# A change to a kernel

A Trainium2 kernel in raw Bass. Each change is traced through the code before it is run; then its result is given, and at the end why.

## The inputs

From the reference program:

~~~python
D_MODEL = 1024
BATCH = 1
SEQ = 256
DEPTH = 2
MLA_HEADS = 8
MLA_NOPE = 64
MLA_ROPE = 32
MLA_V = 64
Q_LORA = 384
KV_LORA = 256
DSA_HEADS = 8
DSA_HEAD_DIM = 64
IDX_HEADS = 8
IDX_DIM = 32
TOPK_MAX = 256
D_FF = 2816
N_EXPERTS = 8
TOP_K = 2
D_FF_EXPERT = 3584
ROPE_THETA = 10000.0
Q_BLOCK = 128
NORM_EPS = 1e-5
MAX_POS_OFFSET = 1024
ALPHA = (2 * DEPTH) ** 0.25
BETA = (8 * DEPTH) ** -0.25
N_DENSE = (DEPTH + 1) // 2
N_MOE = DEPTH // 2
IN_SIZES = (
    Q_LORA,
    KV_LORA,
    MLA_ROPE,
    DSA_HEADS * DSA_HEAD_DIM,
    DSA_HEADS * DSA_HEAD_DIM,
    DSA_HEADS * DSA_HEAD_DIM,
    IDX_HEADS * IDX_DIM,
    IDX_DIM,
    IDX_HEADS,
    2 * D_MODEL,
)
D_IN = sum(IN_SIZES)
kernel_name = "hybrid_mla_dsa_deepnorm_moe"
_drawn_inputs = setup_inputs
def setup_inputs(seed: int = 0) -> dict:
    key = jax.random.key(seed)
    ks = jax.random.split(key, 24)
    def nrm(k, shape, fan_in, s=1.0):
        return jax.random.normal(k, shape, jnp.float32) * (s * fan_in ** -0.5)
    def gain(k, shape):
        return 1.0 + 0.01 * jax.random.normal(k, shape, jnp.float32)
    x = jax.random.normal(ks[0], (BATCH, SEQ, D_MODEL), jnp.float32)
    offset = jax.random.randint(ks[1], (BATCH, 1), 0, MAX_POS_OFFSET, dtype=jnp.int32)
    positions = offset + jnp.arange(SEQ, dtype=jnp.int32)[None, :]
    return {
        "x": x,
        "positions": positions,
        "w_in": nrm(ks[2], (DEPTH, D_MODEL, D_IN), D_MODEL),
        "mla_q_norm": gain(ks[3], (DEPTH, Q_LORA)),
        "w_uq": nrm(ks[4], (DEPTH, Q_LORA, MLA_HEADS * (MLA_NOPE + MLA_ROPE)), Q_LORA),
        "mla_kv_norm": gain(ks[5], (DEPTH, KV_LORA)),
        "w_ukv": nrm(ks[6], (DEPTH, KV_LORA, MLA_HEADS * (MLA_NOPE + MLA_V)), KV_LORA),
        "w_o_mla": nrm(ks[7], (DEPTH, MLA_HEADS * MLA_V, D_MODEL), MLA_HEADS * MLA_V, BETA),
        "w_o_dsa": nrm(ks[8], (DEPTH, DSA_HEADS * DSA_HEAD_DIM, D_MODEL), DSA_HEADS * DSA_HEAD_DIM, BETA),
        "w_out": nrm(ks[9], (DEPTH, D_MODEL, D_MODEL), D_MODEL, BETA),
        "ln1_g": gain(ks[10], (DEPTH, D_MODEL)),
        "ln1_b": 0.01 * jax.random.normal(ks[11], (DEPTH, D_MODEL), jnp.float32),
        "ln2_g": gain(ks[12], (DEPTH, D_MODEL)),
        "ln2_b": 0.01 * jax.random.normal(ks[13], (DEPTH, D_MODEL), jnp.float32),
        "dense_w1": nrm(ks[14], (N_DENSE, D_MODEL, D_FF), D_MODEL),
        "dense_w3": nrm(ks[15], (N_DENSE, D_MODEL, D_FF), D_MODEL),
        "dense_w2": nrm(ks[16], (N_DENSE, D_FF, D_MODEL), D_FF, BETA),
        "moe_router": nrm(ks[17], (N_MOE, D_MODEL, N_EXPERTS), D_MODEL),
        "moe_w1": nrm(ks[18], (N_MOE, N_EXPERTS, D_MODEL, D_FF_EXPERT), D_MODEL),
        "moe_w3": nrm(ks[19], (N_MOE, N_EXPERTS, D_MODEL, D_FF_EXPERT), D_MODEL),
        "moe_w2": nrm(ks[20], (N_MOE, N_EXPERTS, D_FF_EXPERT, D_MODEL), D_FF_EXPERT, BETA),
    }
def setup_inputs(seed=0):
    import zlib
    import numpy as np
    out = dict(_drawn_inputs(seed))
    spreads = {}
    factors = {'mla_q_norm': 8.0, 'mla_kv_norm': 8.0, 'ln1_g': 2.971, 'ln2_g': 2.952, 'ln2_b': 3.467}
    for name, (base, spread) in spreads.items():
        noise = np.random.default_rng([zlib.crc32(name.encode()), seed]).standard_normal(out[name].shape)
        drawn = base * np.exp(spread * noise) if base else spread * noise
        out[name] = __import__('jax').numpy.asarray(drawn.astype(out[name].dtype))
    for name, factor in factors.items():
        out[name] = (out[name] * factor).astype(out[name].dtype)
    return out
~~~

## The kernel

This version passes the check below. Parts that the changes do not touch are left out, as marked.

~~~python
from contextlib import ExitStack
import concourse.bass as bass
from concourse import mybir
ALU = mybir.AluOpType
ACT = mybir.ActivationFunctionType
F32 = mybir.dt.float32
F32R = mybir.dt.float32r
I32 = mybir.dt.int32
AX_X = mybir.AxisListType.X
P = 128
D = 1024
SEQ = 256
T = SEQ // P
DEPTH = 2
KD = D // P
HEADS = 8
NOPE, ROPE, VDIM = 64, 32, 64
QK = NOPE + ROPE
Q_LORA, KV_LORA = 384, 256
DH = 64
IDX_HEADS, IDX_DIM = 8, 32
N_SEL = min(256, SEQ // 4)
D_FF = 2816
EXPERTS = 8
D_FFE = 3584
EPS = 1e-5
ALPHA = (2 * DEPTH) ** 0.25
THETA = 10000.0
C_Q = 0
C_KV = C_Q + Q_LORA
C_KR = C_KV + KV_LORA
C_DQ = C_KR + ROPE
C_DK = C_DQ + HEADS * DH
C_DV = C_DK + HEADS * DH
C_IQ = C_DV + HEADS * DH
C_IK = C_IQ + IDX_HEADS * IDX_DIM
C_IW = C_IK + IDX_DIM
C_GA = C_IW + IDX_HEADS
C_GB = C_GA + D
D_IN = C_GB + D
W = 512
STARTS = sorted(range(0, D_IN, W), key=lambda c: not c <= C_IQ < c + W)
CHUNKS = [(c, min(W, D_IN - c)) for c in STARTS]
NCH = len(CHUNKS)
assert STARTS[0] + W >= C_GA
def chunks_to(col):
    return 1 + sum(c < col for c in STARTS[1:])
DENSE = [(0, D_FF % W)] + [(c, W) for c in range(D_FF % W, D_FF, W)]
NG = D_FFE // W
CAP = P
MASKED = -1e30
TAKEN = -3e38
FLOOR = -3.2e38
SCATTER = ((2, 3), (1, 4))
CREDIT = 1
UNUSED = 3e38
ROUND = 1.5 * 2 ** 23
TWO_PI = 6.283185307179586
HALF_PI = TWO_PI / 4
PI_F = 3.1415925
RQ = ROPE // 2
RD = DH // 2
NF = RQ + RD
UNIT = 4 * W
RAW = 7
SPLIT = 3
HEAD, REST = 0, 1
DG = len(DENSE)
PER_DENSE = 6 * DG
def ffn_units(groups):
    units = []
    for g in range(groups):
        units += [("w1", g, 0), ("w1", g, 1), ("w3", g, 0), ("w3", g, 1)]
        if g:
            units += [("w2", g - 1, 0), ("w2", g - 1, 1)]
    return units + [("w2", groups - 1, 0), ("w2", groups - 1, 1)]
def mixer_units(l):
    return ([("in", l, c, k) for c in range(NCH) for k in range(2)] + [("uq", l, 0), ("uq", l, 1), ("ukv", l)]
            + [(w, l, h) for h in range(2) for w in ("oa", "ob")] + [("out", l, h, k) for k in range(2) for h in range(2)])
MIXER = len(mixer_units(0))
LAYER = MIXER + PER_DENSE
STREAM = mixer_units(0) + ffn_units(DG) + mixer_units(1)
JOB = ffn_units(NG)
# ... lines 84 to 91 stand in the diff
    def short(v):
        return float((np.float32(v).view(np.uint32) & np.uint32(0xFFFFC000)).view(np.float32))
    hi = short(TWO_PI)
    mid = short(TWO_PI - hi)
    return hi, mid, TWO_PI - hi - mid
def build(nc, a, out):
    ctx = ExitStack()
    with ctx:
        def sb(name, shape, dt=F32):
            return ctx.enter_context(nc.sbuf_tensor(name, shape, dt))
        def sem(name):
            return ctx.enter_context(nc.semaphore(name))
        where = [(nc.sbuf_base + 63) // 64 * 64]
        def region(size):
            where[0] += size
            return where[0] - size
        def put(name, shape, at, dt=F32):
            return nc.alloc_sbuf_tensor_at(name, shape, dt, offset=at)
        def fixed(name, shape, dt=F32):
            size = 4
            for n in shape[1:]:
                size *= n
            return put(name, shape, region((size + 31) // 32 * 32), dt)
        raw = fixed("raw", [P, RAW, UNIT])
        split = fixed("split", [P, SPLIT, 2, UNIT], F32R)
        x = fixed("x", [P, T, D])
        r_xT = region(2 * KD * SEQ * 4)
        xT = put("xT", [P, 2, KD, SEQ], r_xT, F32R)
        qm = put("qm", [P, T, HEADS * QK], r_xT)
        r_proj = region(T * D_IN * 4)
        proj = put("proj", [P, T, D_IN], r_proj)
        r_att = region((2 * 5 * SEQ + 2 * W) * 4)
        cT = put("cT", [P, 2, 5, SEQ], r_att, F32R)
        ropeA = put("ropeA", [P, W], r_att + 2 * 5 * SEQ * 4)
        ropeB = put("ropeB", [P, W], r_att + (2 * 5 * SEQ + W) * 4)
        NSM, NPT = 4, 3
        sm = put("sm", [P, NSM, 384], r_att)
        pT = put("pT", [P, NPT, 384], r_att + NSM * 384 * 4)
        junk = put("junk", [P, Q_LORA], r_att)
        trig = put("trig", [P, T, 2 * NF], r_att + 4096)
        turns = put("turns", [P, T, 2 * NF], r_att + 5120)
        invf = put("invf", [P, NF], r_att + 6144)
        posi = put("posi", [P, T], r_att + 6400, I32)
        posf = put("posf", [P, T], r_att + 6432)
        r_km = region(T * HEADS * QK * 4)
        km = put("km", [P, T, HEADS * QK], r_km)
        r_vm = region(T * HEADS * VDIM * 4)
        vm = put("vm", [P, T, HEADS * VDIM], r_vm)
        r_qT = region(HEADS * SEQ * 4)
        r_kT = region(HEADS * SEQ * 4)
# ... lines 142 to 152 stand in the diff
        causal = fixed("causal", [P, T, SEQ])
        select = fixed("select", [P, T, SEQ])
        score = fixed("score", [P, T, SEQ])
        o_tok = [[proj[:, t, C_DQ + m * W:C_DQ + (m + 1) * W] for t in range(T)] for m in range(2)]
        silu = put("silu", [P, T, W], r_proj)
        hid = put("hid", [P, T, W], r_proj + 4096)
        hT = put("hT", [P, 2, 4, SEQ], r_proj + 8192, F32R)
        xeT = put("xeT", [P, 2, KD, CAP], r_proj + 16384, F32R)
        y = put("y", [P, T, D], r_proj + 24576)
        hT_odd = put("hT_odd", [P, 2, 4, SEQ], r_proj + 16384, F32R)
        oe = put("oe", [P, D], r_xT)
        xs = [put("x_head", [P, T, D], r_qT, F32R), put("x_rest", [P, T, D], r_dT, F32R)]
        pick = put("pick", [P, T, CAP], r_km, F32R)
        comb_at = put("comb_at", [P, T, CAP], r_km + 1024)
        combT = put("combT", [P, SEQ], r_km + 2048)
        slot_no = put("slot_no", [P, 2 * CAP], r_km + 3072)
        before = put("before", [P, P], r_km + 4096)
        ones = put("ones", [P, P], r_km + 4608)
        wr = put("wr", [P, KD * EXPERTS], r_km + 5120)
        wrs = put("wrs", [P, 2, KD * EXPERTS], r_km + 5376, F32R)
        logitsT = put("logitsT", [EXPERTS, SEQ], r_vm + 1024)
        small = put("small", [P, 192], r_vm)
        rt = small[:, 0:160].rearrange("p (t n) -> p t n", t=T)
        r_list, r_top, r_keys = rt[:, :, 0:16], rt[:, :, 16:24], rt[:, :, 24:32]
        r_sel, r_exp, r_comb, r_pos = (rt[:, :, 32 + 8 * i:40 + 8 * i] for i in range(4))
        r_one = rt[:, :, 72:76]
        cur = small[:, 160:164]
        ident = fixed("ident", [P, P])
        rope32 = fixed("rope32", [P, T, 2, ROPE])
        rope64 = fixed("rope64", [P, T, 2, DH])
        gcol = fixed("gcol", [P, DEPTH, 5])
        expo = fixed("expo", [P, 1])
        stat = fixed("stat", [P, T, 2, 6])
        mv = fixed("mv", [P, T, 2])
        rstd = fixed("rstd", [P, T, 2])
        rms = fixed("rms", [P, T, 4])
        top8 = fixed("top8", [P, T, 8])
        mx = fixed("mx", [P, 16, T])
        den = fixed("den", [P, 16, T])
        rden = fixed("rden", [P, T, HEADS])
        flags = fixed("flags", [1, 64])
        jobs = fixed("jobs", [1, 32], I32)
        assert where[0] <= nc.sbuf_usable_end
        bank = [ctx.enter_context(nc.psum_tensor(f"bank{i}", [P, W], F32)) for i in range(8)]
        landed = [sem(f"landed{i}") for i in range(RAW)]
        xs_head, xs_rest = sem("x_head"), sem("x_rest_on_tokens")
        landed_early = [sem(f"landed_early{i}") for i in range(len(EARLY))]
        heads_made, rests_made = sem("unit_heads_made"), sem("unit_rests_made")
        x_in, small_in, router_in, lnp_in, out_done = (sem(n) for n in ("x_in", "small_in", "router_in", "lnp_in", "out_done"))
        half_mm, w2_tile, ya_mm, w1_half, w3_half = (sem(n) for n in ("first_halves_mm", "w2_first_tile_mm", "mla_branch_mm", "w1_first_half_mm", "w3_first_half_mm"))
        c_rest, o_rest, m_rest, x_rest, h_rest, gat_rest, wr_ready = (
            sem(n) for n in ("latents_rest", "heads_rest", "merged_rest", "x_rest", "hidden_rest", "gathered_rest", "router_split"))
        consts = sem("consts_ready")
        sin_in, trig_done, tables = sem("sin_in_ready"), sem("trig_done"), sem("rope_tables_ready")
        proj_mm, proj_ev = sem("proj_mm"), sem("proj_evacuated")
        idx_roped, dsa_roped, kr_roped, qm_roped = (sem(n) for n in ("idx_roped", "dsa_roped", "kr_roped", "qm_roped"))
        idx_tr, idx_ev, dots_mm, relu_ev, scored, selected = (
            sem(n) for n in ("idx_turned", "idx_evacuated", "dots_mm", "relu_ready", "head_scored", "keys_selected"))
        sq_done, ms_ready, rms_ready, lat_norm, c_tr, c_ev = (
            sem(n) for n in ("squares_summed", "mean_square_ready", "rms_ready", "latents_normed", "latents_turned", "latents_evacuated"))
        uq_mm, uq_ev, ukv_mm, ukv_ev, kr_put = (sem(n) for n in ("uq_mm", "uq_evacuated", "ukv_mm", "ukv_evacuated", "key_rope_placed"))
        dsa_tr, dsa_ev, mq_tr, mq_ev, mk_tr, mk_ev = (
            sem(n) for n in ("dsa_turned", "dsa_evacuated", "mla_q_turned", "mla_q_evacuated", "mla_k_turned", "mla_k_evacuated"))
        qk_mm, row_max, probs, p_tr, p_ev, pv_mm, o_ev = (
            sem(n) for n in ("qk_mm", "row_max_ready", "probs_ready", "probs_turned", "probs_evacuated", "pv_mm", "heads_normed"))
        o_tr, oT_ev, y_mm, merged, m_tr, m_ev, out_mm = (
            sem(n) for n in ("heads_turned", "heads_evacuated", "branches_mm", "merged", "merged_turned", "merged_evacuated", "out_mm"))
        ln_var, ln_rstd, ln_done, x_tr, x_ev = (sem(n) for n in ("ln_variance", "ln_rstd", "ln_done", "x_turned", "x_evacuated"))
        w1_mm, w3_mm, silu_ev, hid_ev, h_tr, h_ev, w2_mm = (
            sem(n) for n in ("w1_mm", "w3_mm", "silu_ready", "hidden_ready", "hidden_turned", "hidden_evacuated", "w2_mm"))
        route_mm, logits_ev, logits_tr, chosen, exp_done, pos_mm, placed, routed = (
            sem(n) for n in ("router_mm", "logits_evacuated", "logits_turned", "experts_chosen", "router_exp_done", "positions_mm", "places_ready", "routed"))
        slot_ids, cur_put, pick_put, comb_put = (sem(n) for n in ("slot_ids_ready", "expert_column_ready", "pick_ready", "combine_ready"))
        gat_mm, gat_ev, comb_tr, comb_ev, oe_ev, sc_mm, y_add = (
            sem(n) for n in ("gather_mm", "gather_evacuated", "combine_turned", "combine_evacuated", "expert_out_ready", "scatter_mm", "y_added"))
        pool_passed = sem("pool_passed_wait")
        dve_step, act_step, pool_step = sem("dve_step"), sem("act_step"), sem("pool_step")
        def number(unit):
            return STREAM.index(unit)
        def used_up(unit):
            kind = unit[0]
            if kind in ("w1", "w3"):
                full, half = (w1_mm, w1_half) if kind == "w1" else (w3_mm, w3_half)
                return (full, T * (unit[1] + 1)) if unit[2] else (half, unit[1] + 1)
            if kind == "w2":
                return w2_mm, 2 * unit[1] + unit[2] + 1
            l = unit[1]
            if kind == "in":
                return (proj_mm, T * NCH * l + T * (unit[2] + 1)) if unit[3] else (half_mm, HALVES * l + unit[2] + 1)
            if kind == "out":
                return (out_mm, 4 * l + 2 * (unit[2] + 1)) if unit[3] else (half_mm, HALVES * l + NCH + unit[2] + 1)
            if kind == "uq":
                return uq_mm, 4 * l + 2 * (unit[2] + 1)
            if kind == "ukv":
                return ukv_mm, 4 * (l + 1)
            return (ya_mm, 2 * l + unit[2] + 1) if kind == "oa" else (y_mm, 4 * l + 2 * (unit[2] + 1))
        def job_used_up(j, m):
            kind, g, half = JOB[m]
            past = 0 if m >= 0 else NG
            if kind == "w2":
                return w2_mm, 2 * NG * j + (2 * (DG - past) + 2 * g + half + 1)
            if half:
                return (w1_mm if kind == "w1" else w3_mm), NG * j + (T * DG - past + g + 1)
            return (w1_half if kind == "w1" else w3_half), NG * j + (DG - past + g + 1)
        def by_k(w, c, n, k0, k):
            return w[k0 * P:(k0 + k) * P, c:c + n].rearrange("(k p) n -> p k n", p=P)
        def source(unit):
            kind = unit[0]
            if kind == "in":
                c, n = CHUNKS[unit[2]]
                return by_k(a["w_in"][unit[1]], c, n, 4 * unit[3], 4), 4, n
            if kind == "out":
                return by_k(a["w_out"][unit[1]], unit[2] * W, W, 4 * unit[3], 4), 4, W
            if kind == "uq":
                return by_k(a["w_uq"][unit[1]], unit[2] * 384, 384, 0, 3), 3, 384
            if kind == "ukv":
                return by_k(a["w_ukv"][unit[1]], 0, 2 * W, 0, 2), 2, 2 * W
            if kind in ("oa", "ob"):
                return by_k(a[{"oa": "w_o_mla", "ob": "w_o_dsa"}[kind]][unit[1]], unit[2] * W, W, 0, 4), 4, W
            c, n = DENSE[unit[1]]
            if kind == "w2":
                return by_k(a["dense_w2"][0], unit[2] * W, W, c // P, n // P), n // P, W
            return by_k(a["dense_" + kind][0], c, n, 4 * unit[2], 4), 4, n
        def shape_of(n):
            return source(STREAM[n])[1:] if n < FIRST else (4, W)
        def as_weights(view, k, n):
# ... lines 279 to 286 stand in the diff
            k, cols = shape_of(n)
            act.wait_ge(landed[n % RAW], 16 * (n // RAW + 1))
            if n >= SPLIT:
                act.wait_ge(*used_up(STREAM[n - SPLIT]))
            act.copy(split[:, n % SPLIT, HEAD, 0:k * cols], raw[:, n % RAW, 0:k * cols]).then_inc(heads_made, 1)
        def make_rest(dve, n):
            k, cols = shape_of(n)
            dve.wait_ge(heads_made, n + 1)
            dve.tensor_tensor(split[:, n % SPLIT, REST, 0:k * cols], raw[:, n % RAW, 0:k * cols],
                              split[:, n % SPLIT, HEAD, 0:k * cols].bitcast(F32), ALU.subtract).then_inc(rests_made, 1)
        def job_head(act, j, m):
# ... lines 298 to 306 stand in the diff
            n = FIRST + m
            dve.wait_ge(heads_made, PER_JOB * j + (n + 1))
            dve.tensor_tensor(split[:, n % SPLIT, REST, :], landing(n, j)[:, :],
                              split[:, n % SPLIT, HEAD, :].bitcast(F32), ALU.subtract).then_inc(rests_made, 1)
        block = ctx.enter_context(nc.Block())
        def crowded_experts(eng, body):
            eng.wait_ge(routed, 1)
            many = eng.value_load(jobs[0:1, 2 * EXPERTS:2 * EXPERTS + 1], min_val=0, max_val=4)
            with eng.If(many > 0):
                with eng.Fori(0, EXPERTS) as e:
                    crowded = eng.value_load(jobs[0:1, bass.ds(e, 1)], min_val=0, max_val=1)
                    with eng.If(crowded > 0):
                        rank = eng.value_load(jobs[0:1, bass.ds(e + EXPERTS, 1)], min_val=0, max_val=4)
                        body(rank + EXPERTS, e)
            return many
        def all_jobs(eng, job):
            job(0, True)
            with eng.Fori(1, EXPERTS) as e:
                job(e, False)
            return crowded_experts(eng, lambda j, e: job(j, False))
        @block.sync
        def _(sp):
            sp.dma_start(x[:, :, :], a["x"][0].rearrange("(t p) d -> p t d", p=P)).then_inc(x_in, 16)
            for n, unit in enumerate(STREAM):
                if n >= RAW:
# ... lines 332 to 338 stand in the diff
                    w = a["moe_" + kind][0][e]
                    src = by_k(w, half * W, W, 4 * g, 4) if kind == "w2" else by_k(w, g * W, W, 4 * half, 4)
                    if is_early(n, j):
# ... lines 342 to 349 stand in the diff
                expert_stream(e, e)
            crowded_experts(sp, expert_stream)
            for t in range(T):
                sp.wait_ge(ln_done, T * (2 * DEPTH - 1) + t + 1)
                sp.dma_start(out[0, t * P:(t + 1) * P, :], x[:, t, :]).then_inc(out_done, 16)
            sp.wait_ge(out_done, T * 16)
        def slot_constants(pool):
            pool.wait_ge(merged, 4 * DEPTH)
            pool.memset(r_list[:, :, EXPERTS:16], UNUSED).then_inc(slot_ids, 1)
            pool.memset(ones[:, :], 1.0).then_inc(slot_ids, 1)
            pool.wait_ge(slot_ids, 2)
            pool.affine_select(out=before[:, :], in_=ones[:, :], compare_op=ALU.is_gt, fill=0.0,
                               base=0, pattern=[[1, P]], channel_multiplier=-1).then_inc(slot_ids, 1)
            pool.iota(slot_no[:, :], pattern=[[1, 2 * CAP]], base=0, channel_multiplier=0,
                      allow_small_or_imprecise_dtypes=True).then_inc(slot_ids, 1)
            pool.wait_ge(slot_ids, 4)
        def pool_experts(pool):
            pool.wait_ge(placed, 1)
            def one_hots(j, e, half):
                ids = slot_no[:, half * CAP:(half + 1) * CAP]
                pool.wait_ge(comb_put, j + CREDIT)
                pool.tensor_copy(cur[:, 0:2], r_pos[:, :, bass.ds(e, 1)].rearrange("p t n -> p (t n)"))
                pool.tensor_copy(cur[:, 2:4], r_comb[:, :, bass.ds(e, 1)].rearrange("p t n -> p (t n)")).then_inc(cur_put, 1)
                pool.wait_ge(cur_put, j + 1)
                pool.wait_ge(gat_mm, 2 * j + CREDIT)
                pool.sem_inc(pool_passed, 1)
                for t in range(T):
                    ins = pool.tensor_scalar(pick[:, t, :], ids, cur[:, t:t + 1], None, ALU.is_equal)
                ins.then_inc(pick_put, 1)
                pool.wait_ge(pick_put, j + 1)
                pool.wait_ge(comb_tr, j + CREDIT)
                for t in range(T):
                    ins = pool.tensor_tensor(comb_at[:, t, :], pick[:, t, :].bitcast(F32), cur[:, 2 + t:3 + t].to_broadcast([P, CAP]), ALU.mult)
                ins.then_inc(comb_put, 1)
            pool.sem_inc(comb_put, CREDIT)
            with pool.Fori(0, EXPERTS) as e:
                one_hots(e, e, 0)
            crowded_experts(pool, lambda j, e: one_hots(j, e, 1))
        @block.gpsimd
        def _(pool):
            n = [0]
            def step(ins):
                n[0] += 1
                ins.then_inc(pool_step, 1)
                pool.wait_ge(pool_step, n[0])
            step(pool.memset(ident[:, :], 0.0))
            step(pool.memset(causal[:, :, :], 0.0))
            step(pool.memset(expo[:, :], -0.5))
            step(pool.affine_select(out=ident[:, :], in_=ident[:, :], compare_op=ALU.not_equal, fill=1.0,
                                    base=0, pattern=[[-1, P]], channel_multiplier=1))
            for t in range(T):
                step(pool.affine_select(out=causal[:, t, :], in_=causal[:, t, :], compare_op=ALU.is_ge, fill=MASKED,
                                        base=t * P, pattern=[[-1, SEQ]], channel_multiplier=1))
            pool.sem_inc(consts, 1)
            for l in range(DEPTH):
                for t in range(T):
                    k = T * l + t + 1
                    pool.wait_ge(ms_ready, k)
                    pool.tensor_tensor(rms[:, t, 2:4], rms[:, t, 0:2], expo[:, :].to_broadcast([P, 2]), ALU.pow).then_inc(rms_ready, 1)
                if l == 1:
                    slot_constants(pool)
                for s in range(2):
                    if l == 1 and s == 1:
                        pool_experts(pool)
                    for t in range(T):
                        k = T * (2 * l + s) + t + 1
                        pool.wait_ge(ln_var, k)
                        pool.tensor_tensor(rstd[:, t, 1:2], rstd[:, t, 0:1], expo[:, :], ALU.pow).then_inc(ln_rstd, 1)
        def load_ln(act, l, s):
            g, b = (("ln1_g", "ln1_b"), ("ln2_g", "ln2_b"))[s]
            if s == 0:
                act.wait_ge(y_mm, 4 * (l + 1))
            else:
                act.wait_ge(ln_done, T * (2 * l + 1))
            act.dma_start(lnp[:, 0, :], a[g][l:l + 1, :].partition_broadcast(P)).then_inc(lnp_in, 16)
            act.dma_start(lnp[:, 1, :], a[b][l:l + 1, :].partition_broadcast(P)).then_inc(lnp_in, 16)
        def blocks(b, k):
            return b[:, 0:k * P].rearrange("p (k s) -> p k s", k=k)
        def hT_of(g):
            return hT_odd if g % 2 else hT
        def slots_of(g):
            return slice(g % 2 * CAP, (g % 2 + 1) * CAP)
        def act_dense(act):
            def silus(g):
                n = DENSE[g][1]
                for t in range(T):
                    k = T * g + t
                    act.wait_ge(w1_mm, k + 1)
                    if g:
                        act.wait_ge(hid_ev, k - 1)
                    act.activation(silu[:, t, 0:n], bank[2 * t][:, 0:n], ACT.Silu).then_inc(silu_ev, 1)
            def turned(g):
                k = DENSE[g][1] // P
                for t in range(T):
                    act.wait_ge(h_tr, T * g + t + 1)
                    act.copy(hT_of(g)[:, HEAD, 0:k, t * P:(t + 1) * P], blocks(bank[2 * t], k)).then_inc(h_ev, 1)
            for m, (kind, g, half) in enumerate(ffn_units(DG)):
                if (kind, half) == ("w1", 1):
                    silus(g)
                if (kind, half) == ("w2", 0) and g + 1 < DG:
                    turned(g + 1)
                if (kind, g, half) == ("w3", 0, 1):
                    turned(0)
                if m < PER_DENSE - 1:
                    make_head(act, MIXER + m + SPLIT)
        def router_weights(act):
            act.wait_ge(slot_ids, 4)
            act.dma_start(wr[:, :].rearrange("p (k e) -> p k e", k=KD), a["moe_router"][0].rearrange("(k p) e -> p k e", p=P)).then_inc(router_in, 16)
            act.wait_ge(router_in, 16)
            act.copy(wrs[:, HEAD, :], wr[:, :]).then_inc(wr_ready, 1)
        def act_experts(act):
            for t in range(T):
                act.wait_ge(ln_done, T * 2 * DEPTH - 2 * T + t + 1)
                act.copy(xs[HEAD][:, t, :], x[:, t, :]).then_inc(xs_head, 1)
            act.wait_ge(chosen, 1)
            act.activation(r_exp, r_exp, ACT.Exp).then_inc(exp_done, 1)
            def expert_out(j, h):
                act.wait_ge(w2_mm, 2 * NG * j + (2 * (DG + NG) - 1 + h))
                act.wait_ge(sc_mm, 4 * j + CREDIT)
                act.copy(oe[:, h * W:(h + 1) * W], bank[4 + h][:, :]).then_inc(oe_ev, 1)
            def job(j, is_first):
                def turned(g):
                    act.wait_ge(h_tr, NG * j + (T * DG + g + 1))
                    act.copy(hT[:, HEAD, :, slots_of(g)], blocks(bank[6], 4)).then_inc(h_ev, 1)
                if not is_first:
                    for h in range(2):
                        job_head(act, j, h)
                        expert_out(j - 1, h)
                for h in range(2):
                    act.wait_ge(gat_mm, 2 * j + (h + 1 + CREDIT))
                    act.copy(xeT[:, HEAD, 4 * h:4 * h + 4, :], blocks(bank[6 + h], 4)).then_inc(gat_ev, 1)
                if not is_first:
# ... lines 482 to 495 stand in the diff
                        act.wait_ge(comb_tr, j + (1 + CREDIT))
                        act.wait_ge(sc_mm, 4 * j + CREDIT)
                        act.copy(combT[:, :], bank[7][:, 0:SEQ]).then_inc(comb_ev, 1)
            act.sem_inc(comb_ev, CREDIT)
            act.sem_inc(oe_ev, CREDIT)
            extra = all_jobs(act, job)
            for h in range(2):
                expert_out(extra + (EXPERTS - 1), h)
        @block.scalar
        def _(act):
            act.dma_start(posi[:, :], a["positions"].rearrange("o (t p) -> p (o t)", p=P), allow_slow_non_contiguous=True).then_inc(small_in, 16)
            act.dma_start(invf[:, :], a["inv_freq"].partition_broadcast(P)).then_inc(small_in, 16)
            for l in range(DEPTH):
                act.dma_start(gcol[:, l, 0:3], a["mla_q_norm"][l].rearrange("(k p) -> p k", p=P), allow_slow_non_contiguous=True).then_inc(small_in, 16)
                act.dma_start(gcol[:, l, 3:5], a["mla_kv_norm"][l].rearrange("(k p) -> p k", p=P), allow_slow_non_contiguous=True).then_inc(small_in, 16)
            def turned_x(k, between):
                for t in range(T):
                    for h in range(2):
                        n = 2 * t + h
                        act.wait_ge(x_tr, 4 * k + n + 1)
                        act.copy(xT[:, HEAD, 4 * h:4 * h + 4, t * P:(t + 1) * P], blocks(bank[n], 4)).then_inc(x_ev, 1)
                    if t == 0:
                        make_head(act, between)
            turned_x(0, 0)
            for n in range(1, SPLIT):
                make_head(act, n)
            for l in range(DEPTH):
                first = LAYER * l
                def head(m):
                    make_head(act, first + m)
                def chunk(c):
                    c0, n = CHUNKS[c]
                    for t in range(T):
                        k = T * c + t
                        act.wait_ge(proj_mm, T * NCH * l + k + 1)
                        src, dst = bank[k % 4], proj[:, t, c0:c0 + n]
                        raw_cols = max(0, min(n, C_GA - c0))
                        if raw_cols == n:
                            act.copy(dst, src[:, 0:n]).then_inc(proj_ev, 1)
                        elif raw_cols == 0:
                            act.activation(dst, src[:, 0:n], ACT.Sigmoid).then_inc(proj_ev, 1)
                        else:
                            act.copy(dst[:, 0:raw_cols], src[:, 0:raw_cols])
                            act.activation(dst[:, raw_cols:n], src[:, raw_cols:n], ACT.Sigmoid).then_inc(proj_ev, 1)
                def squares():
                    for t in range(T):
                        if l or t:
                            act.wait_ge(sq_done, T * l + t)
                        act.wait_ge(proj_ev, T * (NCH * l + chunks_to(C_KR)))
                        if l:
                            act.wait_ge(rms_ready, T * (l - 1) + t + 1)
                        act.activation(junk[:, 0:Q_LORA], proj[:, t, C_Q:C_KV], ACT.Square, accum_out=rms[:, t, 0:1]).then_inc(act_step, 1)
                        act.wait_ge(act_step, T * l + t + 1)
                        act.activation(junk[:, 0:KV_LORA], proj[:, t, C_KV:C_KR], ACT.Square, accum_out=rms[:, t, 1:2]).then_inc(sq_done, 1)
                def indexer_turned():
                    for t in range(T):
                        act.wait_ge(idx_tr, T * l + t + 1)
                        act.copy(iT[:, :, t * P:(t + 1) * P], blocks(bank[4 + t], 3)).then_inc(idx_ev, 1)
                def relus(heads):
                    for h in heads:
                        k = IDX_HEADS * l + h
                        act.wait_ge(dots_mm, k + 1)
                        if h >= 4:
                            act.wait_ge(scored, k - 3)
                        act.activation(relu[:, h % 4, :], bank[4 + h % 4][:, 0:384], ACT.Relu,
                                       scale=float(IDX_HEADS * IDX_DIM) ** -0.5).then_inc(relu_ev, 1)
                def latents_turned():
                    for t in range(T):
                        act.wait_ge(c_tr, T * l + t + 1)
                        act.wait_ge(small_in, 6 * 16)
                        for k in range(5):
                            b = bank[4 + 2 * t + k // 4]
                            ins = act.activation(cT[:, HEAD, k, t * P:(t + 1) * P], b[:, (k % 4) * P:(k % 4 + 1) * P], ACT.Copy,
                                                 scale=gcol[:, l, k:k + 1])
                        ins.then_inc(c_ev, 1)
                for m in range(2 * NCH):
                    head(m + SPLIT)
                    if m % 2:
                        chunk(m // 2)
                    if l == 0 and m == 1:
# ... lines 576 to 586 left out
                for h in range(2):
                    head(2 * NCH + h + SPLIT)
# ... lines 589 to 591 left out
                head(2 * NCH + 2 + SPLIT)
# ... lines 593 to 624 left out
                def turned_merged(h):
                    for t in range(T):
                        act.wait_ge(m_tr, 4 * l + 2 * h + t + 1)
                        act.copy(xT[:, HEAD, 4 * h:4 * h + 4, t * P:(t + 1) * P], blocks(bank[4 * (1 - h) + t], 4)).then_inc(m_ev, 1)
                for m in range(21, 28):
                    head(m + SPLIT)
# ... lines 631 to 638 left out
                turned_x(2 * l + 1, first + 28 + SPLIT)
                load_ln(act, l, 1)
                if l == 0:
                    act_dense(act)
                    turned_x(2, LAYER + SPLIT - 1)
                else:
                    act_experts(act)
        def rest_of(dve, dst, src, done):
            return dve.tensor_tensor(dst[REST], src, dst[HEAD].bitcast(F32), ALU.subtract).then_inc(done, 1)
        def dve_dense(dve, step, layer_norm, first_half_stats, add_residual):
# ... lines 649 to 657 left out
            def turned(g):
                k = DENSE[g][1] // P
                for t in range(T):
                    dve.wait_ge(h_ev, T * g + t + 1)
                    rest_of(dve, [hT_of(g)[:, i, 0:k, t * P:(t + 1) * P] for i in (HEAD, REST)], blocks(bank[2 * t], k), h_rest)
            for m, (kind, g, half) in enumerate(ffn_units(DG)):
                if (kind, half) == ("w3", 1):
                    hidden(g)
                if (kind, half) == ("w2", 0) and g + 1 < DG:
                    turned(g + 1)
                if (kind, g, half) == ("w3", 0, 1):
                    turned(0)
# ... lines 670 to 672 left out
                if m < PER_DENSE - 2:
                    make_rest(dve, MIXER + m + SPLIT)
# ... lines 675 to 678 left out
        def dve_experts(dve, step):
# ... lines 680 to 682 left out
            dve.wait_ge(route_mm, 1)
# ... lines 684 to 712 left out
            make_rest(dve, FIRST + SPLIT - 1)
# ... lines 714 to 718 left out
            dve.sem_inc(routed, 1)
# ... lines 720 to 724 left out
            def job(j, is_first):
# ... lines 726 to 735 left out
                def hidden(g):
                    k = T * DG + g + 1
                    dve.wait_ge(silu_ev, NG * j + k)
                    dve.wait_ge(w3_mm, NG * j + k)
                    dve.wait_ge(h_tr, NG * j + (k - (2 if g else 1)))
                    dve.tensor_tensor(hid[:, g % 2, :], silu[:, g % 2, :], bank[1 + 2 * (g % 2)][:, :], ALU.mult).then_inc(hid_ev, 1)
                def turned(g):
                    dve.wait_ge(h_ev, NG * j + (T * DG + g + 1))
                    rest_of(dve, [hT[:, i, :, slots_of(g)] for i in (HEAD, REST)], blocks(bank[6], 4), h_rest)
                for m, (kind, g, half) in enumerate(JOB):
                    if (kind, half) == ("w3", 1):
                        hidden(g)
                    if (kind, g, half) == ("w2", NG - 2, 0):
                        turned(NG - 1)
                    if m + SPLIT < PER_JOB:
                        job_rest(dve, j, m + SPLIT)
                    if (kind, half) == ("w1", 1) and g:
                        turned(g - 1)
# ... lines 754 to 756 left out
            dve.sem_inc(y_add, CREDIT)
# ... lines 758 to 761 left out
        def _(dve):
# ... lines 763 to 793 left out
            def rope(v, t, heads, d, tab, done=None):
# ... lines 795 to 802 left out
                if done is None:
                    step(ins)
                else:
                    ins.then_inc(done[0], 1)
                    dve.wait_ge(done[0], done[1])
# ... lines 808 to 821 left out
            def layer_norm(k, src, second_half, turned=None):
# ... lines 823 to 839 left out
                if turned is not None:
                    for h in range(2):
                        rest_x(turned, 0, h)
                centre(1)
                scale(1)
                if turned is not None:
                    for h in range(2):
                        rest_x(turned, 1, h)
# ... lines 848 to 852 left out
            for unit in range(1, SPLIT):
# ... lines 854 to 856 left out
            for l in range(DEPTH):
# ... lines 858 to 920 left out
                for m in range(2 * NCH):
                    rest(m + SPLIT)
# ... lines 923 to 941 left out
                rest(18 + SPLIT)
# ... lines 943 to 977 left out
                for u in range(16):
                    maxima(u)
                    if u == 4:
                        rest(19 + SPLIT)
                    if u == 8:
                        rest(20 + SPLIT)
# ... lines 984 to 990 left out
                def merge(h):
                    for t in range(T):
                        ga, gb = proj[:, t, C_GA + h * W:C_GA + (h + 1) * W], proj[:, t, C_GB + h * W:C_GB + (h + 1) * W]
                        dve.wait_ge(y_mm, 4 * l + 2 * h + t + 1)
# ... lines 995 to 1004 left out
                for m in range(21, 28):
# ... lines 1006 to 1014 left out
                    rest(m + SPLIT)
# ... lines 1016 to 1019 left out
                if l == 0:
                    layer_norm(0, x, lambda t: out_half(t, 1), 1)
                    rest(28 + SPLIT)
                    dve_dense(dve, step, layer_norm, first_half_stats, add_residual)
                    make_rest(dve, LAYER + SPLIT - 2)
                    make_rest(dve, LAYER + SPLIT - 1)
# ... lines 1026 to 1034 left out
        def split_ready(pe, n):
            pe.wait_ge(rests_made, n + 1)
# ... lines 1037 to 1040 left out
        def pe_mixer(pe, l, tp, turn_x, x_split):
# ... lines 1042 to 1183 left out
            def branch(name, m, h):
                w = unit(name, l, h)
                for t in range(T):
# ... lines 1187 to 1189 left out
                    if m:
                        ins.then_inc(y_mm, 1)
                if m == 0:
                    ins.then_inc(ya_mm, 1)
            def turn_merged(h):
                for t in range(T):
# ... lines 1196 to 1198 left out
                    ins.then_inc(m_tr, 1)
# ... lines 1200 to 1221 left out
        def pe_dense(pe, tp, turn_x, x_split):
# ... lines 1223 to 1229 left out
            for m, t in [(m, t) for m in range(PER_DENSE) for t in range(T)]:
# ... lines 1231 to 1238 left out
                if kind == "w2":
# ... lines 1240 to 1259 left out
        def pe_experts(pe, tp, turn_x, x_split):
# ... lines 1261 to 1271 left out
            ins.then_inc(route_mm, 1)
# ... lines 1273 to 1291 left out
            def job(j, is_first):
# ... lines 1293 to 1296 left out
                pe.wait_ge(h_rest, NG * j + g0)
# ... lines 1298 to 1307 left out
                def turn(g):
                    pe.wait_ge(hid_ev, NG * j + (g0 + g + 1))
                    pe.wait_ge(h_rest, NG * j + (g0 + g))
# ... lines 1311 to 1313 left out
                for m, (kind, g, half) in enumerate(JOB):
                    n = FIRST + m
                    w = halves(n, 4, W)
                    if kind == "w2":
                        if half == 0:
                            pe.wait_ge(h_rest, NG * j + (g0 + g + 1))
                    elif half == 0:
                        if (kind, g) == ("w3", 0):
                            pe.wait_ge(y_add, 4 * j + CREDIT)
                        elif g >= 2:
                            pe.wait_ge(hid_ev, NG * j + (g0 + g - 1))
                    pe.wait_ge(rests_made, PER_JOB * j + (n + 1))
                    if kind == "w2":
                        for i in range(4):
                            ins = product(pe, bank[4 + half][:, :], [hT[:, s_, i, slots_of(g)] for s_ in (HEAD, REST)], cols(w, i),
                                          g == 0 and i == 0, g == NG - 1 and i == 3)
# ... lines 1330 to 1338 left out
                    if (kind, g, half) == ("w2", 1, 1):
# ... lines 1340 to 1343 left out
                    if (kind, g, half) == ("w2", NG - 2, 0):
                        turn(NG - 1)
            for ready in (gat_mm, comb_tr, sc_mm):
                pe.sem_inc(ready, CREDIT)
# ... lines 1348 to 1350 left out
        def _(pe):
# ... lines 1352 to 1364 left out
            for l in range(DEPTH):
# ... lines 1366 to 1388 left out
~~~

## The check

Each version is built for the chip and then run in the instruction-level simulator with its race detector on. The run must end, and the outputs must be finite and agree with the reference within bounds. A version can fail by a data race, a semaphore race, a deadlock, NaN or inf, wrong values, a read of memory that it has not written, or a refusal by the build. The simulator fills memory that was never written with NaN and refuses most reads of bytes that still belong to an earlier tile.

## Change 1, to the kernel above

~~~diff
--- before.py
+++ after.py
@@ -84,8 +84,7 @@
 FIRST = len(STREAM)
 PER_JOB = len(JOB)
 HALVES = NCH + 2
-EARLY = [FIRST + SPLIT - 1 + RAW + i for i in range(4)]
-assert len(EARLY) <= RAW
+EARLY = [FIRST + SPLIT + RAW + i for i in range(5)]
 assert PER_JOB % RAW == 0 and PER_JOB % SPLIT == 0 and len(ffn_units(DG)) == PER_DENSE
 def split_2pi():
     import numpy as np
@@ -142,11 +141,12 @@
         qTm = put("qTm", [QK, HEADS, SEQ], r_qT)
         kTm = put("kTm", [QK, HEADS, SEQ], r_kT)
         oT = put("oT", [P, 2, 2, 4, SEQ], r_qT, F32R)
+        assert r_proj + 40960 + UNIT * 4 <= r_km
         relu = put("relu", [P, 4, 384], r_kT)
         lnp = put("lnp", [P, 2, D], r_kT)
         r_dT = region(2 * 4 * SEQ * 4)
         early = [put(f"early{i}", [P, UNIT], at) for i, at in enumerate(
-            (r_att, r_proj + 24576, r_xT, r_xT + UNIT * 4))]
+            (r_proj + 24576, r_proj + 32768, r_proj + 40960, r_xT, r_xT + UNIT * 4))]
         dT = put("dT", [P, 2, 4, SEQ], r_dT)
         qTd, kTd = dT[:, 0], dT[:, 1]
         iT = dT[:, 0, 0:3, :]
@@ -279,8 +279,13 @@
             return view[:, 0:k * n].rearrange("p (k n) -> p k n", k=k)
         def is_early(n, j):
             return type(j) is int and n in EARLY
+        def ring_turn(n, j):
+            return n if type(j) is int and n < EARLY[0] else n - len(EARLY)
         def landing(n, j):
-            return early[EARLY.index(n)] if is_early(n, j) else raw[:, n % RAW, :]
+            return early[EARLY.index(n)] if is_early(n, j) else raw[:, ring_turn(n, j) % RAW, :]
+        def slot_before(n, j):
+            before_ = ring_turn(n, j) - RAW
+            return before_ if type(j) is int and before_ < EARLY[0] else before_ + len(EARLY)
         def halves(n, k, cols):
             return [as_weights(split[:, n % SPLIT, i, :], k, cols) for i in (HEAD, REST)]
         def make_head(act, n):
@@ -298,9 +303,9 @@
             n = FIRST + m
             if is_early(n, j):
                 act.wait_ge(landed_early[EARLY.index(n)], 16)
-                act.sem_inc(landed[n % RAW], 16)
             else:
-                act.wait_ge(landed[n % RAW], j * (16 * PER_JOB // RAW) + 16 * (n // RAW + 1))
+                r = ring_turn(n, j)
+                act.wait_ge(landed[r % RAW], j * (16 * PER_JOB // RAW) + 16 * (r // RAW + 1))
             act.wait_ge(*job_used_up(j, m - SPLIT))
             act.copy(split[:, n % SPLIT, HEAD, :], landing(n, j)[:, :]).then_inc(heads_made, 1)
         def job_rest(dve, j, m):
@@ -332,7 +337,7 @@
                     sp.wait_ge(rests_made, n - RAW + 1)
                 src, k, cols = source(unit)
                 sp.dma_start(as_weights(raw[:, n % RAW, :], k, cols), src).then_inc(landed[n % RAW], 16)
-            last_use = [(y_mm, 4 * DEPTH), (m_tr, 4 * DEPTH), (route_mm, 1), (route_mm, 1)]
+            last_use = [(m_tr, 4 * DEPTH)] * 3 + [(route_mm, 1)] * 2
             def expert_stream(j, e):
                 for m, (kind, g, half) in enumerate(JOB):
                     n = FIRST + m
@@ -342,8 +347,8 @@
                         sp.wait_ge(*last_use[EARLY.index(n)])
                         done = landed_early[EARLY.index(n)]
                     else:
-                        sp.wait_ge(rests_made, PER_JOB * j + (n - RAW + 1))
-                        done = landed[n % RAW]
+                        sp.wait_ge(rests_made, PER_JOB * j + (slot_before(n, j) + 1))
+                        done = landed[ring_turn(n, j) % RAW]
                     sp.dma_start(as_weights(landing(n, j), 4, W), src).then_inc(done, 16)
             expert_stream(0, 0)
             with sp.Fori(1, EXPERTS) as e:
@@ -482,14 +487,14 @@
                     job_head(act, j, 2)
                 for m, (kind, g, half) in enumerate(JOB):
                     up_end = (kind, half) == ("w1", 1)
+                    if (kind, g, half) == ("w2", NG - 2, 0):
+                        turned(NG - 1)
+                    if m + SPLIT < PER_JOB:
+                        job_head(act, j, m + SPLIT)
                     if up_end:
                         act.wait_ge(w1_mm, NG * j + (T * DG + g + 1))
                         act.wait_ge(hid_ev, NG * j + (T * DG + max(g - 1, 0)))
                         act.activation(silu[:, g % 2, :], bank[2 * (g % 2)][:, :], ACT.Silu).then_inc(silu_ev, 1)
-                    if (kind, g, half) == ("w2", NG - 2, 0):
-                        turned(NG - 1)
-                    if m + SPLIT < PER_JOB:
-                        job_head(act, j, m + SPLIT)
                     if up_end and g:
                         turned(g - 1)
                     if (kind, g, half) == ("w2", 1, 1):
~~~

### Trace

1. The diff in order.
 - `EARLY` goes from 4 units to 5, and its first moves from `FIRST + SPLIT - 1 + RAW` to `FIRST + SPLIT + RAW`; the length assert goes.
 - A new assert bounds `r_proj + 40960 + UNIT * 4` by `r_km`.
 - The `early` addresses become r_proj+24576, +32768, +40960, r_xT, r_xT+8192.
 - New `ring_turn` and `slot_before`; `landing` uses `ring_turn`.
 - `job_head` drops `act.sem_inc(landed[n % RAW], 16)` and waits by turn.
 - `last_use` becomes three of `m_tr` 8 and two of `route_mm` 1.
 - `expert_stream` waits and signals by turn.
 - In ACT's `job`, `turned(NG - 1)` and `job_head` move ahead of the `silu` block.

2. Constants. D_IN = 4552, so NCH = 9. MIXER = 18+3+4+4 = 29, DG = 6, PER_DENSE = 36, and FIRST = 29+36+29 = 94. PER_JOB = 42. Old EARLY was 103..106; the new one is 104..108. `landed_early` follows `len(EARLY)`, so five semaphores exist, one more than before.

3. Do the turns stay continuous? In job 0, units 94..103 keep turns 94..103, units 104..108 are early, and 109..135 become turns 104..130. In job 1, unit 94 gives r = 89, which with the job's 42 is turn 131, next after 130. Slot: 89 % 7 = 5 and 131 % 7 = 5. Wait value: 96 + 16*(12+1) = 304, and turn 131 needs 16*(18+1) = 304. The last unit of job 7, n = 135, has r = 130 and value 672 + 16*19 = 976; absolute turn 424 gives 16*(60+1) = 976. Each turn adds exactly one 16 to its slot. The dropped `sem_inc` stood in for a skipped turn; turns are no longer skipped, so nothing misses it.

4. Does SP overwrite a raw slot too soon? `slot_before(109, 0)`: turn 104, before 97, wait `rests_made` ≥ 98; unit 97 sat in slot 97 % 7 = 6, and turn 104 is slot 6. n = 115: before 103, slot 5, held by unit 103. n = 116: turn 111, before 104, not below 104, so 109, which did use turn 104. n = 135: turn 130, before 123, so 128. For a register j: n = 94 gives 82+5 = 87, wait 42j+88, for j = 1 unit 129, whose turn was 124 = 131-7. The rest is made after the head (`dve.wait_ge(heads_made, ...)`), so both readers are finished. Crowded jobs use `rank + EXPERTS`, a register, and continue the same arithmetic.

5. Do all three engines name the same bytes? SP, `job_head` and `job_rest` all go through `landing(n, j)`. Heads 94..96 go through `make_head` with `n % RAW`: `first + 28 + SPLIT` = 96 is the last, and `ring_turn` is n for these. Agreement holds.

6. Unit 103 is now a ring unit: SP waits `rests_made` ≥ 97, the rest of unit 96, made by `make_rest(dve, FIRST + SPLIT - 1)` in `dve_experts` after `dve.wait_ge(route_mm, 1)`. Can that wait for SP? Unit 96 landed in an earlier turn, its head is taken in `turned_x`, and units 94..102 need rests up to 95+1 = 96, which `rest(27 + SPLIT)` reaches. The router weights come over ACT's own DMA. Nothing up to that rest needs unit 103 or later, so the early loads are merely later. The cost is time.

7. Space of the buffers. r_att = r_proj + 36416, size 14336, so r_km = r_proj + 50752. The assert asks 49152 ≤ 50752, true. UNIT*4 = 8192. Early 1 covers r_proj+32768 to r_att+4544; early 2 covers r_att+4544 to r_att+12736. r_xT holds 16384 bytes, exactly two units. No overlap among the five.

8. Who last uses early 1 and 2? Token tile 1 of `proj` starts at byte 18208, so early 1 begins at column 3640, inside the C_GB gates read by `merge`. Its wait is `m_tr` ≥ 8, and m_tr counts 4l + 2h + t + 1, so 8 is the last merged turn. Turns follow merges; the PE lines that wait for `merged` are left out. `sm`, `pT` and `cT` feed attention and latents, upstream of `y_mm` and the merge. `ropeA` at r_att+10240 and 448 bytes of `ropeB` are newly covered. Could a late DVE scratch use lie there? The rope bodies are omitted, yet step 6 puts every early DMA behind `rests_made` 97, hence behind all DVE work before that rest, layer norm of the mixer included. No printed experts line names these tensors.

9. Other expert tensors: `silu`, `hid`, `hT`, `xeT` end at r_proj+24576. `y` is 8192 bytes at r_proj+24576, the place of early 0. Unit 104 lived there before too (old index 1), so its lifetime against `y` keeps the same end, the rest of unit 104. `oe` at r_xT: units 107 and 108 (m = 13, 14) sit there now. `expert_out(0, 0)` waits `w2_mm` ≥ 25, job 0's last group, and PE waits for each unit's rest before its products, so those reads are over. The xT reads end with `route_mm`, the wait kept for these two.

10. Reordered ACT block. At m = 1 (w1, 0, 1) `job_head(4)` waits `job_used_up(j, 1)` = `w1_mm` ≥ 7j+13, exactly what the silu waits on next. At m = 11 (g = 2) it is 7j+15, again equal. At m = 35 (g = 6) it is 7j+19. So the only added wait is the landing of unit m+3. Could that landing need this silu? Its ring predecessor is unit m-4 or older, whose rest DVE makes at iteration m-7, before `hidden(g)` at m+2. For m = 11 in job 0, unit 14 is n = 108, early, needing only `route_mm` and SP's progress; SP's prior waits are on rests ≤ 97, `m_tr` 8 and `route_mm` 1.

11. Does the move change `turned`? `turned(NG - 1)` fires at m = 38, where `up_end` is false, so its order is unchanged. `turned(g - 1)` still follows both silu and head. Split HEAD slot n % 3 is written after the used-up wait; silu touches `silu` and a bank only. No new conflict.

12. Weighing. Turn arithmetic, slot reuse and counts close in numbers. The riskiest new access is the DMA into r_proj+32768..49152 over gate and scratch bytes; `m_tr` 8 together with the `rests_made` 97 wait of unit 103 closes it, with the merge body unseen. The forecast is a pass.

Verdict before the run: it passes the check (chance of passing: 88 in 100).

### Result

The version passed the check.

## Why change 1 passed

A near version failed with a data race:

~~~text
RaceCondition: Single-core race (core 0)
WRITE(raw_49) without proper synchronization with prior op READ(raw_49) which is DVE instruction #764, but this WRITE is only synchronized with DVE instructions through #763. The current op is SDMA packets on HWDGE queue of SP (qSPDynamicHW) engines 0,1,2,3,4,5,6,7,8,9,10,11,12,13,14,15 (#137 on engine 0).
Prior Instruction I-4127 : DVE TensorTensor wait:S[unit_heads_made]>=130 out=[dt.float32r@split_50_set+2048:[[12288, 128], [1, 2048]]] in=[dt.float32@raw_49_set+10240:[[14336, 128], [1, 2048]], dt.float32@split_50_set:[[12288, 128], [1, 2048]]] op=AluOpType.subtract  update:S[unit_rests_made]++1
[cut]
~~~

From that version to this one:

~~~diff
--- before.py
+++ after.py
@@ -286,5 +286,5 @@
         def slot_before(n, j):
             before_ = ring_turn(n, j) - RAW
-            return before_ if before_ < EARLY[0] else before_ + len(EARLY)
+            return before_ if type(j) is int and before_ < EARLY[0] else before_ + len(EARLY)
         def halves(n, k, cols):
             return [as_weights(split[:, n % SPLIT, i, :], k, cols) for i in (HEAD, REST)]
@@ -488,12 +488,12 @@
                 for m, (kind, g, half) in enumerate(JOB):
                     up_end = (kind, half) == ("w1", 1)
+                    if (kind, g, half) == ("w2", NG - 2, 0):
+                        turned(NG - 1)
+                    if m + SPLIT < PER_JOB:
+                        job_head(act, j, m + SPLIT)
                     if up_end:
                         act.wait_ge(w1_mm, NG * j + (T * DG + g + 1))
                         act.wait_ge(hid_ev, NG * j + (T * DG + max(g - 1, 0)))
                         act.activation(silu[:, g % 2, :], bank[2 * (g % 2)][:, :], ACT.Silu).then_inc(silu_ev, 1)
-                    if (kind, g, half) == ("w2", NG - 2, 0):
-                        turned(NG - 1)
-                    if m + SPLIT < PER_JOB:
-                        job_head(act, j, m + SPLIT)
                     if up_end and g:
                         turned(g - 1)
~~~

The fragile place is the first ring load of job 1. `expert_stream(0, 0)` passes an integer, the later jobs a register, so no unit of a later job is early. Its unit 94 has `ring_turn` 89, in absolute terms turn 89 + 42 = 131, slot 5. The tenant of turn 124 was unit 129 of job 0. `slot_before` gives 82 + 5 = 87 only because `type(j) is int and before_ < EARLY[0]` is false for a register. SP then waits for `rests_made` ≥ 42 + 88 = 130, the rest of unit 129.

The near version lacked the type test. 82 is below 104, so it waited for 42 + 83 = 125, five rests short. Its message fits: the read waits for `unit_heads_made` >= 130, which is unit 129, at element offset 10240 = 5 × 2048, slot 5. SP's #137 fits that load if numbering starts at 0: one `x` load, 94 stream loads and 42 of job 0 precede it. The credit to DVE through #763 fits SP's last wait of job 0, for unit 135: `rests_made` ≥ 129, the rest of unit 128, which DVE makes just before that of unit 129.

The rule comes from the code and the message: a raw slot may be refilled only after the DVE subtract that reads it. The reordered ACT block also differs, but the message does not concern it.

The trace in hindsight. The forecast was right. Step 4 decided it: the register case was worked as "82+5 = 87, wait 42j+88, for j = 1 unit 129", the exact pair in the near version's message. Step 3's turn 131 in slot 5 agrees. Step 8 rested on omitted bodies of `merge` and the rope code, and step 9 on left-out writers of `y`; step 12 named the early loads over gate and scratch bytes as riskiest. For the simulator, the pass settles those doubts for the checked inputs. It settles nothing about the chip, which was not run.

To carry over. When a ring skips some units in a first job traced with an integer and later jobs use a register, recompute the previous tenant and its wait value at the job boundary for both kinds of index.
